# A change to a kernel

A Trainium2 kernel in Tile. Each change is traced through the code before it is run; then its result is given, and at the end why.

## The inputs

From the reference program:

~~~python
D_MODEL = 1024
BATCH = 1
SEQ = 256
DEPTH = 2
MIX_WIDTH = D_MODEL
CONV_WIDTH = MIX_WIDTH // 2
CONV_GROUPS = 4
CONV_WIN = 31
DN_WIDTH = MIX_WIDTH - CONV_WIDTH
DN_HEADS = 4
DN_HEAD_DIM = DN_WIDTH // DN_HEADS
SHORT_CONV = 4
CHUNK = 64
D_FF_DENSE = 2816
N_EXPERTS = 8
TOP_K = 2
D_FF_EXPERT = 3584
N_DENSE = (DEPTH + 1) // 2
N_MOE = DEPTH // 2
DEEPNORM_ALPHA = (2 * DEPTH) ** 0.25
DEEPNORM_BETA = (8 * DEPTH) ** -0.25
LN_EPS = 1e-5
RMS_EPS = 1e-6
L2_EPS = 1e-6
IN_SIZES = (CONV_WIDTH, CONV_WIDTH, DN_WIDTH, DN_WIDTH, DN_WIDTH, DN_WIDTH, DN_HEADS, DN_HEADS)
IN_COLS = sum(IN_SIZES)
IN_SPLITS = tuple(int(s) for s in np.cumsum(IN_SIZES)[:-1])
kernel_name = "hybrid_conformer_deltanet_deepnorm_moe"
_drawn_inputs = setup_inputs
def setup_inputs(seed: int = 0) -> dict:
    key = jax.random.key(seed)
    ks = jax.random.split(key, 24)
    f32 = jnp.float32
    nrm = lambda k, shape, scale: jax.random.normal(k, shape, f32) * scale
    dt = jnp.exp(jax.random.uniform(ks[8], (DEPTH, DN_HEADS), f32, np.log(1e-3), np.log(1e-1)))
    return {
        "x": nrm(ks[0], (BATCH, SEQ, D_MODEL), 1.0),
        "w_in": nrm(ks[1], (DEPTH, D_MODEL, IN_COLS), D_MODEL ** -0.5),
        "conv_dw_w": nrm(ks[2], (DEPTH, CONV_WIN, CONV_WIDTH), CONV_WIN ** -0.5),
        "conv_dw_b": nrm(ks[3], (DEPTH, CONV_WIDTH), 0.02),
        "conv_ln_g": 1.0 + nrm(ks[4], (DEPTH, CONV_WIDTH), 0.02),
        "conv_ln_b": nrm(ks[5], (DEPTH, CONV_WIDTH), 0.02),
        "short_conv_w": nrm(ks[6], (DEPTH, SHORT_CONV, 3 * DN_WIDTH), SHORT_CONV ** -0.5),
        "a_log": jnp.log(jax.random.uniform(ks[7], (DEPTH, DN_HEADS), f32, 1.0, 16.0)),
        "dt_bias": dt + jnp.log(-jnp.expm1(-dt)),
        "out_norm_g": 1.0 + nrm(ks[9], (DEPTH, DN_HEAD_DIM), 0.02),
        "w_out": nrm(ks[10], (DEPTH, MIX_WIDTH, D_MODEL), MIX_WIDTH ** -0.5 * DEEPNORM_BETA),
        "ln_mix_g": 1.0 + nrm(ks[11], (DEPTH, D_MODEL), 0.02),
        "ln_mix_b": nrm(ks[12], (DEPTH, D_MODEL), 0.02),
        "ffn_w_gate": nrm(ks[13], (N_DENSE, D_MODEL, D_FF_DENSE), D_MODEL ** -0.5),
        "ffn_w_up": nrm(ks[14], (N_DENSE, D_MODEL, D_FF_DENSE), D_MODEL ** -0.5),
        "ffn_w_down": nrm(ks[15], (N_DENSE, D_FF_DENSE, D_MODEL), D_FF_DENSE ** -0.5 * DEEPNORM_BETA),
        "router_w": nrm(ks[16], (N_MOE, D_MODEL, N_EXPERTS), D_MODEL ** -0.5),
        "moe_w_gate": nrm(ks[17], (N_MOE, N_EXPERTS, D_MODEL, D_FF_EXPERT), D_MODEL ** -0.5),
        "moe_w_up": nrm(ks[18], (N_MOE, N_EXPERTS, D_MODEL, D_FF_EXPERT), D_MODEL ** -0.5),
        "moe_w_down": nrm(ks[19], (N_MOE, N_EXPERTS, D_FF_EXPERT, D_MODEL), D_FF_EXPERT ** -0.5 * DEEPNORM_BETA),
        "ln_ffn_g": 1.0 + nrm(ks[20], (DEPTH, D_MODEL), 0.02),
        "ln_ffn_b": nrm(ks[21], (DEPTH, D_MODEL), 0.02),
    }
def setup_inputs(seed=0):
    import zlib
    import numpy as np
    out = dict(_drawn_inputs(seed))
    spreads = {}
    factors = {'conv_dw_b': 4.045, 'conv_ln_g': 5.105, 'conv_ln_b': 5.693, 'out_norm_g': 8.0}
    for name, (base, spread) in spreads.items():
        noise = np.random.default_rng([zlib.crc32(name.encode()), seed]).standard_normal(out[name].shape)
        drawn = base * np.exp(spread * noise) if base else spread * noise
        out[name] = __import__('jax').numpy.asarray(drawn.astype(out[name].dtype))
    for name, factor in factors.items():
        out[name] = (out[name] * factor).astype(out[name].dtype)
    return out
~~~

## The kernel

This version passes the check below. Parts that the changes do not touch are left out, as marked.

~~~python
from contextlib import ExitStack
import concourse.bass as bass
import concourse.tile as tile
from concourse import mybir
from concourse._compat import with_exitstack
F32 = mybir.dt.float32
F32R = mybir.dt.float32r
BF16 = mybir.dt.bfloat16
I32 = mybir.dt.int32
U32 = mybir.dt.uint32
AF = mybir.ActivationFunctionType
OP = mybir.AluOpType
PSUM = bass.MemoryType.PSUM
P = 128
T = 256
D = 1024
KD = 8
NH = 4
CT = 4
CW = 31
NE = 8
FF = 2816
# ... lines 23 to 31 stand in the diff
HL_BUFS = 4
C_ID, C_TRIU, C_STRIU, C_IOTA, C_NEGA, C_NEGL, C_MASK = 0, 128, 256, 384, 512, 640, 768
C_B16 = C_MASK + 128 * len(LEVELS)
C_M16, C_EYE4, C_N = C_B16 + 128, C_B16 + 256, C_B16 + 384
S_DWW, S_DWB, S_LNG, S_LNB, S_SCW, S_ALOG, S_DTB = 0, 124, 128, 132, 136, 184, 188
S_N = 192
@with_exitstack
def tile_hybrid_trunk(ctx: ExitStack, tc: tile.TileContext, A: dict, out: bass.AP, stop=None):
    nc = tc.nc
    pe, act, dve, pool = nc.tensor, nc.scalar, nc.vector, nc.gpsimd
    const = ctx.enter_context(tc.tile_pool(name="const", bufs=1))
    stream = ctx.enter_context(tc.tile_pool(name="stream", bufs=2))
# ... lines 44 to 60 stand in the diff
    maskb = const.tile([P, len(LEVELS) + 3, P], BF16, name="maskb")
    dve.tensor_copy(maskb, cst[:, C_MASK:].rearrange("p (a c) -> p a c", c=P))
    mask = [maskb[:, i] for i in range(len(LEVELS))]
    b16, m16, eye4 = [maskb[:, len(LEVELS) + i] for i in range(3)]
    ident_a = const.tile([P, P], F32, name="ident_a")
    dve.tensor_scalar(ident_a, ident, ALPHA, None, op0=OP.mult)
# ... lines 67 to 70 left out
    eps6 = const.tile([P, 1], F32, name="eps6")
    dve.memset(eps6, 1e-6)
    identb = const.tile([P, P], BF16, name="identb")
    dve.tensor_copy(identb, ident)
    negm = const.tile([P, 2, NH, P], BF16, name="negm")
    for i, c in enumerate((C_NEGA, C_NEGL)):
# ... lines 77 to 85 stand in the diff
        dve.tensor_copy(h, src)
        dve.tensor_tensor(l, src, h.bitcast(F32), op=OP.subtract)
        return h, l
    wlh, wll = split_small("wlog", wlog[:, 0:2], [P, 2, KD, 32])
    rwt = const.tile([P, KD, NE], F32, name="rwt")
    dve.tensor_copy(rwt, wlog[:, 2, :, 0:NE])
    dwh = const.tile([P, 2, CT * CW], F32, name="dwh")
    dve.tensor_scalar(dwh, small[:, :, S_DWW:S_DWW + CT * CW], 0.5, None, op0=OP.mult)
    nega = const.tile([P, 2, NH], F32, name="nega")
    act.activation(nega, small[:, :, S_ALOG:S_ALOG + NH], AF.Exp)
    dve.tensor_scalar(nega, nega, -1.0, None, op0=OP.mult)
# ... lines 97 to 102 stand in the diff
            raw = stream.tile([P, 2048], F32, name="raw", bufs=RAW_BUFS)
# ... lines 104 to 109 stand in the diff
        act.activation(hi, src, AF.Copy)
        eng.tensor_tensor(low, src, hi.bitcast(F32), op=OP.subtract)
        return hi, low
    def halves(ap, eng):
        raw = load_w(ap)
        for i in range(2):
            yield i, *split_half(raw, i, eng)
    def rsqrt(v, n, tag):
# ... lines 118 to 120 left out
        dve.tensor_scalar(y.bitcast(I32), t.bitcast(I32), -1.0, float(0x5F3759DF), op0=OP.mult, op1=OP.add)
        for _ in range(3):
            dve.tensor_tensor(t, y, y, op=OP.mult)
            dve.scalar_tensor_tensor(t, t, -0.5, v, op0=OP.mult, op1=OP.mult)
            dve.scalar_tensor_tensor(y, t, 1.5, y, op0=OP.add, op1=OP.mult)
# ... lines 126 to 130 left out
    def load_gb(g, b, l, own=None):
        if own is None:
            t = stream.tile([P, 2, D], F32, name="lngb", tag="raw", bufs=RAW_BUFS)
        else:
            t = own.tile([P, 2, D], F32, name="lngb", tag="xTh")
        for i, s in enumerate((g, b)):
            nc.sync.dma_start(t[:, i], bass.AP(tensor=s.tensor, offset=s.offset + l * D, ap=[[0, P], [1, D]]))
        return t
    def residual(tb, rs):
        for n in range(2):
            pe.matmul(rs[n], ident_a, xs[:, tb, n * 512:(n + 1) * 512], start=True, stop=False, skip_group_check=True)
    def token_ln(tb, rs, gb, psum, last=None, split=True):
        st = tiny.tile([P, 2, 6], F32, name="ln_st")
        for n in range(2):
            dve.bn_stats(st[:, n], rs[n])
        mv = tiny.tile([P, 2], F32, name="ln_mv")
        dve.bn_aggr(mv, st)
        v = tiny.tile([P, 1], F32, name="ln_v")
        dve.tensor_scalar(v, mv[:, 1:2], 1e-5, None, op0=OP.add)
        rstd = rsqrt(v, 1, "1")
        for hf in range(2):
            hs = slice(hf * 512, (hf + 1) * 512)
# ... lines 153 to 158 left out
            for k in range(4):
                pe.transpose(pt[:, k], xs[:, tb, (hf * 4 + k) * P:(hf * 4 + k + 1) * P], ident)
            dst = (slice(None), slice(hf * 4, hf * 4 + 4), slice(tb * P, tb * P + P))
            if not split:
                if hf:
                    dve.tensor_copy(hold["xTf"][dst], pt)
                else:
                    act.activation(hold["xTf"][dst], pt, AF.Copy)
                continue
            act.activation(xTh[dst], pt, AF.Copy)
            dve.tensor_tensor(xTl[dst], pt, xTh[dst].bitcast(F32), op=OP.subtract)
    def rowlogits(pl_, psum, wh, wl, name):
        pl = psum.tile([32, T], F32, name="sm")
        for k in range(KD):
            prod3(pl, wh[:, k], wl[:, k], xTh[:, k], xTl[:, k], k == 0, k == KD - 1)
        ls = pl_.tile([32, T], F32, name=name + "_ls")
        dve.tensor_copy(ls, pl)
        pt = psum.tile([P, 2, 32], F32, name="sm")
        for tb in range(2):
            pe.transpose(pt[:, tb], ls[:, tb * P:(tb + 1) * P], ident[:32, :32])
# ... lines 179 to 181 left out
    def mixer(l):
        with ExitStack() as late, tc.tile_pool(name="mixps", bufs=1, space=PSUM) as psum_:
# ... lines 184 to 186 left out
            class mx:
                @staticmethod
                def tile(shape, dt, name, tag=None, bufs=1):
                    tag = tag or name
                    return (mb if tag in ("Lm", "kT", "vT", "cv", "cp", "cvar") else ma).tile(shape, dt, name=name, tag=tag, bufs=bufs)
            class PS:
                @staticmethod
                def tile(shape, dt, name):
                    name = {"tr": "sm"}.get(name, name)
                    return psum_.tile(shape, dt, name=name, bufs={"mm": 2, "sm": 4, "ca": 2}[name])
            psum = PS
            sm_ = small[:, l]
            NI = 2 * NH
            def bc(m, n=NI):
# ... lines 201 to 207 stand in the diff
                            prod3(pp[:, m], hi[:, c], lo[:, c], xTh[:, k], xTl[:, k], k == 0 and m == 0, k == KD - 1)
                return pp
            hp = mx.tile([P, CT, T + CW - 1], F32, name="hp")
            dve.memset(hp[:, :, 0:CW - 1], 0.0)
            def glu(half, g):
                pg = inproj(g)
                sg = mx.tile([P, 2, T], F32, name="sg", tag="scacc", bufs=2)
                act.activation(sg, pg, AF.Tanh, scale=0.5)
                pv = inproj(g + 1)
                dve.scalar_tensor_tensor(hp[:, 2 * half:2 * half + 2, CW - 1:], sg, 1.0, pv, op0=OP.add, op1=OP.mult)
            def shortconv(g, base, dst):
                for half in range(2):
                    acc = mx.tile([P, 2, T], F32, name="scacc", bufs=2)
                    pp = inproj(g + half)
                    for m in range(2):
                        c = 2 * half + m
                        w = sm_[:, S_SCW + 4 * (base + c):S_SCW + 4 * (base + c) + 4]
                        act.activation(acc[:, m], pp[:, m], AF.Copy, scale=w[:, 3:4])
                        for s in (1, 2, 3):
                            dve.scalar_tensor_tensor(acc[:, m, s:], pp[:, m, :T - s], w[:, 3 - s:4 - s], acc[:, m, s:],
                                                     op0=OP.mult, op1=OP.add)
                    act.activation(dst[:, 2 * half:2 * half + 2], acc, AF.Silu)
            def logit_chain():
                lg = rowlogits(mx, psum, wlh[:, l], wll[:, l], "lg")
                eb = mx.tile([P, 2, NH], F32, name="eb")
                ab = mx.tile([P, 2, NH], F32, name="ab")
                ax = mx.tile([P, 2, NH], F32, name="ax")
                ea = mx.tile([P, 2, NH], F32, name="ea")
                act.activation(eb, lg[:, :, 0:NH], AF.Exp, scale=-1.0)
                dve.tensor_tensor(ab, lg[:, :, NH:2 * NH], sm_[:, None, S_DTB:S_DTB + NH].to_broadcast([P, 2, NH]), op=OP.add)
                dve.scalar_tensor_tensor(ax, ab, -1.0, ab, op0=OP.mult, op1=OP.max)
                act.activation(ea, ax, AF.Exp, scale=-1.0)
                uu = mx.tile([P, 2, 2, NH], F32, name="uu")
                dve.tensor_scalar(uu[:, 0], eb, 1.0, None, op0=OP.add)
                dve.tensor_scalar(uu[:, 1], ea, 1.0, None, op0=OP.add)
                lu = mx.tile([P, 2, 2, NH], F32, name="lu")
                act.activation(lu, uu, AF.Ln)
                ru = mx.tile([P, 2, 2, NH], F32, name="ru")
                dve.reciprocal(ru, uu)
                cr = mx.tile([P, 2, NH], F32, name="cr")
                dve.scalar_tensor_tensor(cr, uu[:, 1], -1.0, ea, op0=OP.add, op1=OP.subtract)
                dve.tensor_tensor(cr, cr, ru[:, 1], op=OP.mult)
                sp = mx.tile([P, 2, NH], F32, name="sp")
                dve.scalar_tensor_tensor(sp, ab, 0.0, lu[:, 1], op0=OP.max, op1=OP.add)
                dve.tensor_tensor(sp, sp, cr, op=OP.subtract)
                gg = mx.tile([P, 2, NH], F32, name="gg")
                dve.tensor_tensor(gg, sp, nega[:, l][:, None, :].to_broadcast([P, 2, NH]), op=OP.mult)
                pgc = psum.tile([P, 2, 2, NH], F32, name="sm")
                pe.matmul(pgc[:, 0], triu, gg, start=True, stop=True)
                pe.matmul(pgc[:, 1], ones, gg, start=True, stop=True)
                gc = mx.tile([P, 2, 2, NH], F32, name="gc")
                dve.tensor_copy(gc, pgc)
                return ru[:, 0], lu[:, 0], gc[:, 0], gc[:, 1]
# ... lines 261 to 290 stand in the diff
                for h in range(NH):
                    pe.matmul(pd[:, h], col[:, tb, h:h + 1].to_broadcast([P, P]), ident, start=False, stop=(h == NH - 1))
                dec = mx.tile([P, NH, P], F32, name="dec", bufs=2)
# ... lines 294 to 358 stand in the diff
                dec = decay(tb, 0, gcum, bA)
                pk = psum.tile([P, NH, P], F32, name="sm")
                for h in range(NH):
                    pe.matmul(pk[:, h], kT[:, h, ts], qT[:, h, ts], start=True, stop=True)
                dve.tensor_tensor(attnT[:, tb], dec, pk, op=OP.mult)
            peg = psum.tile([P, NH, P], F32, name="sm")
            for h in range(NH):
                pe.transpose(peg[:, h], gcum[:, 1, h:h + 1].to_broadcast([P, P]), ident)
            qg = mx.tile([P, NH, P], F32, name="qg")
            act.activation(qg, peg, AF.Exp)
            pool.tensor_tensor(qg, qT[:, :, P:], qg, op=OP.mult)
            bK = mx.tile([P, NH], F32, name="bK")
            dve.tensor_tensor(bK, bA[:, 0], glast[:, 0], op=OP.add)
# ... lines 372 to 374 left out
            act.activation(sB, bL[:, 1], AF.Exp)
            dve.tensor_scalar(sB, sB, -1.0, None, op0=OP.mult)
            ssq = mx.tile([P, 2, NH], F32, name="ssq")
            junk2 = mx.tile([P, NH, P], F32, name="junk2", tag="dec", bufs=2)
            for tb in range(2):
                pt = psum.tile([P, NH, P], F32, name="sm")
                for h in range(NH):
                    pe.transpose(pt[:, h], qT[:, h, tb * P:(tb + 1) * P], ident)
                    act.activation(junk2[:, h], pt[:, h], AF.Square, accum_out=ssq[:, tb, h:h + 1])
            dve.tensor_scalar(ssq, ssq, P * 1e-6, P * 1e-12, op0=OP.mult, op1=OP.add)
            vb = mx.tile([P, 2, NH, P], F32, name="vb")
            kd = mx.tile([P, NH, P], F32, name="kd")
            for tb in range(2):
                pt = psum.tile([P, NH, P], F32, name="sm")
                for h in range(NH):
                    pe.transpose(pt[:, h], vT[:, h, tb * P:(tb + 1) * P], ident)
                dve.tensor_tensor(vb[:, tb], pt, beta[:, tb][:, :, None].to_broadcast([P, NH, P]), op=OP.mult)
            pt = psum.tile([P, NH, P], F32, name="sm")
            for h in range(NH):
                pe.transpose(pt[:, h], kT[:, h, 0:P], ident)
            dve.tensor_tensor(kd, pt, sK[:, :, None].to_broadcast([P, NH, P]), op=OP.mult)
            yTh, yTl = [[mx.tile([P, CT, T], F32R, name=n, tag=t, bufs=2 if t == "Lm" else 1) for t in ts]
                        for n, ts in (("yTh", ("Lm", "kT")), ("yTl", ("Lm", "vT")))]
            zg = mx.tile([P, 2, NH, P], F32, name="zg", tag="qT")
            def gate_out(tb, po):
                oss = mx.tile([P, NH], F32, name="oss", bufs=2)
                oq = mx.tile([P, NH, P], F32, name="oq", tag="dec", bufs=2)
                for h in range(NH):
                    act.activation(oq[:, h], po[:, h], AF.Square, accum_out=oss[:, h:h + 1])
                dve.scalar_tensor_tensor(oss, oss, 1.0 / P, ssq[:, tb], op0=OP.mult, op1=OP.add)
                fac = rsqrt(oss, NH, "4")
                o = mx.tile([P, NH, P], F32, name="o", tag="dec", bufs=2)
                pt = psum.tile([P, NH, P], F32, name="sm")
                for h in range(NH):
                    dve.scalar_tensor_tensor(o[:, h], po[:, h], fac[:, h:h + 1], zg[:, tb, h], op0=OP.mult, op1=OP.mult)
                    pe.transpose(pt[:, h], o[:, h], ident)
                dst = (slice(None), slice(None), slice(tb * P, (tb + 1) * P))
                act.activation(yTh[1][dst], pt, AF.Copy)
                dve.tensor_tensor(yTl[1][dst], pt, yTh[1][dst].bitcast(F32), op=OP.subtract)
            u = mx.tile([P, 2, NH, P], F32, name="u", tag="Dm")
            SX = mx.tile([P, 2, NH, P], F32, name="SX", tag="X")
            S1, X2 = SX[:, 0], SX[:, 1]
            pu = psum.tile([P, NH, P], F32, name="sm")
            for h in range(NH):
                pe.matmul(pu[:, h], Em[:, h], vb[:, 0, h], start=True, stop=True)
            act.activation(u[:, 0], pu, AF.Copy)
            pS = psum.tile([P, NH, P], F32, name="sm")
            for h in range(NH):
                pe.matmul(pS[:, h], kd[:, h], u[:, 0, h], start=True, stop=True)
            act.activation(S1, pS, AF.Copy)
            px = psum.tile([P, NH, P], F32, name="sm")
            for h in range(NH):
                pe.matmul(px[:, h], kT[:, h, P:], S1[:, h], start=True, stop=True)
            for h in range(NH):
                dve.scalar_tensor_tensor(X2[:, h], px[:, h], sB[:, h:h + 1], vb[:, 1, h], op0=OP.mult, op1=OP.add)
            pu = psum.tile([P, NH, P], F32, name="sm")
            for h in range(NH):
                pe.matmul(pu[:, h], Em[:, NH + h], X2[:, h], start=True, stop=True)
# ... lines 433 to 439 stand in the diff
                            ts = slice(tb * P, (tb + 1) * P)
                            prod3(pz[tb].rearrange("p h c -> p (h c)"), xTh[:, k, ts], xTl[:, k, ts], hi[:, c], lo[:, c],
                                  k == 0, k == KD - 1)
            for tb in range(2):
                act.activation(zg[:, tb], pz[tb], AF.Silu)
                pool.tensor_tensor(zg[:, tb], zg[:, tb], ong[:, l][:, None, :].to_broadcast([P, NH, P]), op=OP.mult)
            po0 = psum.tile([P, NH, P], F32, name="sm")
# ... lines 447 to 449 left out
            po1 = psum.tile([P, NH, P], F32, name="sm")
            for h in range(NH):
                pe.matmul(po1[:, h], qg[:, h], S1[:, h], start=True, stop=False)
                pe.matmul(po1[:, h], attnT[:, 1, h], u[:, 1, h], start=False, stop=True)
            gate_out(1, po1)
            cv = mx.tile([P, CT, T], F32, name="cv")
            cp = mx.tile([P, CT, T], F32, name="cp")
# ... lines 457 to 474 stand in the diff
            pm = psum.tile([P, T], F32, name="sm")
            for c in range(CT):
                pe.matmul(pm, onesm, cv[:, c], start=(c == 0), stop=(c == CT - 1))
            dve.tensor_tensor(cv, cv, pm[:, None, :].to_broadcast([P, CT, T]), op=OP.subtract)
            csq = mx.tile([P, CT, T], F32, name="csq", tag="cp")
            act.activation(csq, cv, AF.Square)
            pvv = psum.tile([P, 2], F32, name="sm")
# ... lines 482 to 485 left out
            dve.tensor_scalar(cvar, pvv, 1e-5, None, op0=OP.add)
            crs = rsqrt(cvar, 2, "2")
            prb = psum.tile([P, T], F32, name="sm")
            for tb in range(2):
                pe.transpose(prb[:, tb * P:(tb + 1) * P], crs[:, tb:tb + 1].to_broadcast([P, P]), ident)
            dve.tensor_tensor(cv, cv, prb[:, None, :].to_broadcast([P, CT, T]), op=OP.mult)
            for c in range(CT):
                act.activation(cv[:, c], cv[:, c], AF.Silu, scale=sm_[:, S_LNG + c:S_LNG + c + 1],
                               bias=sm_[:, S_LNB + c:S_LNB + c + 1])
            act.activation(yTh[0], cv, AF.Copy)
            dve.tensor_tensor(yTl[0], cv, yTh[0].bitcast(F32), op=OP.subtract)
            early.close()
            if l:
                hold["extra"] = ctx.enter_context(tc.tile_pool(name="pre", bufs=1))
            py = [psum.tile([P, 512], F32, name=n) for n in ("mm", "mm", "ca", "ca")]
            for tb in range(2):
                residual(tb, py[2 * tb:2 * tb + 2])
            def oproj(k, hi, lo, tb, n):
                yk = (1 - k // CT) if DN_FIRST else k // CT
                ts, c = slice(tb * P, (tb + 1) * P), slice(n * 512, (n + 1) * 512)
# ... lines 506 to 512 stand in the diff
                    for tb in range(2):
                        for n in range(2):
                            oproj(2 * g + hf, hi, lo, tb, n)
            gb = load_gb(A["ln_mix_g"], A["ln_mix_b"], l)
            if l:
                hold["xTf"] = acts.tile([P, KD, T], F32, name="xTf", tag="xTh")
            for tb in range(2):
                for n in range(2):
                    for k, hi, lo in tail:
                        oproj(k, hi, lo, tb, n)
                token_ln(tb, py[2 * tb:2 * tb + 2], gb, psum, split=l == 0)
    def ffn(l):
        with tc.tile_pool(name="ffn", bufs=2) as fx, tc.tile_pool(name="ffnps", bufs=1, space=PSUM) as psum_:
            class PS:
                @staticmethod
                def tile(shape, dt, name):
                    return psum_.tile(shape, dt, name=name, bufs={"gu": 3, "y": 4, "tr": 1}[name])
            psum = PS
            NF = FF // P
            py = [psum.tile([P, 512], F32, name="y") for _ in range(4)]
            for tb in range(2):
                residual(tb, py[2 * tb:2 * tb + 2])
# ... lines 535 to 541 stand in the diff
                            prod3(pp[:, m], hi[:, c], lo[:, c], xTh[:, k], xTl[:, k], k == 0 and m == 0, k == KD - 1)
                sg = fx.tile([P, T], F32, name="sg")
                act.activation(sg, pp[:, 0], AF.Silu)
                dve.tensor_tensor(sg, sg, pp[:, 1], op=OP.mult)
                if f % 2 == 0:
                    hT["h"] = fx.tile([P, 2, T], F32R, name="hTh")
                    hT["l"] = fx.tile([P, 2, T], F32R, name="hTl")
                h, lo_ = hT["h"][:, f % 2], hT["l"][:, f % 2]
                act.activation(h, sg, AF.Copy)
                pool.tensor_tensor(lo_, sg, h.bitcast(F32), op=OP.subtract)
                return hT["h"], hT["l"]
            def down(kk, hi, lo, h, lo_, tb, n, last):
                ts, c = slice(tb * P, (tb + 1) * P), slice(n * 512, (n + 1) * 512)
                prod3(py[2 * tb + n], h[:, kk, ts], lo_[:, kk, ts], hi[:, c], lo[:, c], False, last)
            NG = NF // 2
            hs = []
            for g in range(NG):
# ... lines 559 to 569 stand in the diff
                    for i, t in enumerate(tail):
                        down(*t, tb, n, i == 3)
                token_ln(tb, py[2 * tb:2 * tb + 2], gb, psum)
    def moe(l):
        with tc.tile_pool(name="moe", bufs=1) as ex, tc.tile_pool(name="moeps", bufs=1, space=PSUM) as psum_:
            class PS:
                @staticmethod
                def tile(shape, dt, name):
                    return psum_.tile(shape, dt, name=name, bufs={"gu": 4, "y": 2, "sm": 2}[name])
            psum = PS
            xTf = hold["xTf"]
            lg = psum.tile([P, 2, NE], F32, name="sm")
            pp = psum.tile([P, 3, NE], F32, name="sm")
# ... lines 583 to 588 left out
            for tb in range(2):
# ... lines 590 to 594 left out
                for j in range(2):
                    dve.tensor_tensor(sel2[:, j, tb], iota[:, 0:NE], ixf[:, tb, j:j + 1].to_broadcast([P, NE]), op=OP.is_equal)
                dve.tensor_tensor(sel[:, tb], sel2[:, 0, tb], sel2[:, 1, tb], op=OP.add)
# ... lines 598 to 600 left out
                dve.tensor_scalar(posm[:, tb], sel[:, tb], -1e4, 1e4, op0=OP.mult, op1=OP.add)
                dve.tensor_tensor(posm[:, tb], posm[:, tb], pp[:, tb], op=OP.add)
# ... lines 603 to 608 left out
            def gates():
                dve.tensor_tensor(dv, mx8[:, :, 1], mx8[:, :, 0], op=OP.subtract)
# ... lines 611 to 621 left out
            acc = acts.tile([P, 2, D], F32, name="macc", tag="xTl")
            dve.tensor_scalar(acc, xs, ALPHA, None, op0=OP.mult)
            def onehot(e, base):
                pm = ex.tile([P, 2, P], F32, name="pm", bufs=2)
                for tb in range(2):
                    if base:
                        dve.tensor_scalar(pm[:, tb], iota, float(base), posm[:, tb, e:e + 1], op0=OP.add, op1=OP.is_equal)
# ... lines 629 to 631 left out
            def combine(e, pm, ysl):
                pt = psum.tile([P, 2, P], F32, name="sm")
                for tb in range(2):
                    pe.transpose(pt[:, tb], pm[:, tb], ident)
                pmT = ex.tile([P, 2, P], F32, name="pmT", bufs=2)
                dve.tensor_copy(pmT, pt)
                for tb in range(2):
                    for n in range(2):
                        pc = psum.tile([P, 512], F32, name="sm")
                        ns = slice(n * 512, (n + 1) * 512)
                        pe.matmul(pc, pmT[:, tb], ysl[:, ns], start=True, stop=True)
                        dve.scalar_tensor_tensor(acc[:, tb, ns], pc, comb[:, tb, e:e + 1], acc[:, tb, ns], op0=OP.mult, op1=OP.add)
            def dispatch(e):
# ... lines 645 to 647 left out
                for hf in range(2):
                    pt = psum.tile([P, 4, P], F32, name="sm")
                    for tb in range(2):
                        for k in range(4):
                            pe.matmul(pt[:, k], xs[:, tb, (hf * 4 + k) * P:(hf * 4 + k + 1) * P], pm[:, tb],
                                      start=(tb == 0 and k == 0), stop=(tb == 1), skip_group_check=True)
                    s = slice(hf * 4, hf * 4 + 4)
                    act.activation(xh[:, s], pt, AF.Copy)
                    dve.tensor_tensor(xl[:, s], pt, xh[:, s].bitcast(F32), op=OP.subtract)
                return pm, xh, xl
            NJ = FE // 512
            def gateup(e, j, xh, xl, between):
                pg = psum.tile([P, 512], F32, name="gu")
                pu = psum.tile([P, 512], F32, name="gu")
                for kh in range(2):
# ... lines 663 to 669 stand in the diff
                h = ex.tile([P, 512], F32, name="h", bufs=2)
                act.activation(h, pg, AF.Silu)
                dve.tensor_tensor(h, h, pu, op=OP.mult)
                return h
            def turn(h):
                pt = psum.tile([P, 4, P], F32, name="sm")
                for k in range(4):
                    pe.transpose(pt[:, k], h[:, k * P:(k + 1) * P], ident)
                hh = ex.tile([P, 4, P], F32R, name="hh", bufs=2)
                hl = ex.tile([P, 4, P], F32R, name="hl", bufs=2)
                act.activation(hh, pt, AF.Copy)
                dve.tensor_tensor(hl, pt, hh.bitcast(F32), op=OP.subtract)
# ... lines 682 to 688 stand in the diff
                                  j == 0 and kh == 0 and kk == 0, j == NJ - 1 and kh == 1 and kk == 1)
            def finish(e, pm, py):
                ysl = ex.tile([P, D], F32, name="ysl", bufs=1)
                for n in range(2):
                    act.activation(ysl[:, n * 512:(n + 1) * 512], py[n], AF.Copy)
# ... lines 694 to 701 left out
            def do_down():
                e, j, hh, hl = pend
                if j == 0:
                    ys[e] = [psum.tile([P, 512], F32, name="y") for _ in range(2)]
# ... lines 706 to 717 left out
            gb = load_gb(A["ln_ffn_g"], A["ln_ffn_b"], l, acts)
            del hold["extra"]
            rv = nc.values_load(cnti[0:1, 0:1], min_val=0, max_val=T)
            with tc.If(rv > P):
                for e in range(NE):
                    pm = onehot(e, P)
                    xe = ex.tile([P, KD, P], F32, name="xef", tag="xeh", bufs=2)
                    for hf in range(2):
                        pt = psum.tile([P, 4, P], F32, name="sm")
                        for k in range(4):
                            for tb in range(2):
                                pe.matmul(pt[:, k], xs[:, tb, (hf * 4 + k) * P:(hf * 4 + k + 1) * P], pm[:, tb], start=(tb == 0), stop=(tb == 1))
                        act.activation(xe[:, hf * 4:hf * 4 + 4], pt, AF.Copy)
                    py = [psum.tile([P, 512], F32, name="y") for _ in range(2)]
                    for j in range(NJ):
                        pg = psum.tile([P, 512], F32, name="gu")
                        pu = psum.tile([P, 512], F32, name="gu")
                        for kh in range(2):
                            for w, pp in (("mg", pg), ("mu", pu)):
                                raw = load_w(A[w][e, j, kh])
# ... lines 738 to 743 left out
                        pt = psum.tile([P, 4, P], F32, name="sm")
# ... lines 745 to 748 left out
                        for kh in range(2):
                            raw = load_w(A["md"][e, j, kh])
# ... lines 751 to 759 left out
        for tb in range(2):
# ... lines 761 to 771 left out
def layout(inputs):
# ... lines 773 to 776 left out
    A = {}
# ... lines 778 to 796 left out
        A[n] = c(g[s][0].reshape(NE, 2, 4, P, FE // 512, 512).transpose(0, 4, 1, 3, 2, 5).reshape(NE, FE // 512, 2, P, 2048))
    A["md"] = c(g["moe_w_down"][0].reshape(NE, FE // 512, 2, 2, P, D).transpose(0, 1, 2, 4, 3, 5).reshape(NE, FE // 512, 2, P, 2048))
    sm = np.zeros((P, 2, S_N), np.float32)
# ... lines 800 to 808 left out
        A[n] = c(g[n])
    r = np.arange(P)
    p, f = r[:, None], r[None, :]
    cs = np.zeros((P, C_N), np.float32)
# ... lines 813 to 836 left out
~~~

## The check

Each version is built for the chip and then run in the instruction-level simulator with its race detector on. The run must end, and the outputs must be finite and agree with the reference within bounds. A version can fail by a data race, a semaphore race, a deadlock, NaN or inf, wrong values, a read of memory that it has not written, or a refusal by the build. The simulator fills memory that was never written with NaN and refuses most reads of bytes that still belong to an earlier tile. Tile gives a tile its slot at its first write; tiles of one tag take their slots in the order in which the code first writes them, while other ready work may be reordered; a deadlock over slots is found when the kernel is built. The race detector takes semaphore waits and drains, with what follows from them, as order. Queue order serves between TensorE's matmuls and transposes, except in the row-tile case below; on another engine it does not order a compute instruction's write after an earlier compute instruction's read, whatever the distance. It also counts as data races, when nothing orders them, two engines on one PSUM bank and 32-partition quadrant, reads included; two matmuls from different row tiles of one tiling mode into one bank and quadrant; and two Pool instructions in which different Q7 cores both read or both write the same 16 partitions, the cores being counted from each operand's start partition. A wait on an engine's compute instruction covers its earlier compute instructions. Most reads of SBUF or PSUM bytes last written under another tensor's name are refused, padding included.

## Change 1, to the kernel above

~~~diff
--- before.py
+++ after.py
@@ -23,9 +23,9 @@
 FE = 3584
 ALPHA = 4.0 ** 0.25
 LEVELS = (16, 32, 64)
-NPOOL = 12
-LO_DVE = (0, 1)
-C_FIRST = True
+NPOOL = ((12, 12), (12, 12))
+ORDER = (("c0", "log", "k", "kk", "inv", "q", "c1", "v"),) * 2
+LO = ("DDPPPPPPPPPPPPPP", "DDPPPPPPPPPPPPPP")
 DN_FIRST = True
 RAW_BUFS = 7
 RAW2 = 5
@@ -44,17 +44,15 @@
     acts = ctx.enter_context(tc.tile_pool(name="acts", bufs=1))
     tiny = ctx.enter_context(tc.tile_pool(name="tiny", bufs=2))
     xT = stream.tile([P, KD, T], F32, name="xT", tag="raw", bufs=RAW_BUFS)
-    nc.sync.dma_start(xT, A["xt"])
+    for i in range(2):
+        nc.sync.dma_start(xT[:, 4 * i:4 * i + 4], A["xt"][:, 4 * i:4 * i + 4])
     cst = stream.tile([P, C_N], F32, name="cst", tag="raw", bufs=RAW_BUFS)
-    nc.scalar.dma_start(cst, A["cst"])
     small = const.tile([P, 2, S_N], F32, name="small")
-    nc.scalar.dma_start(small, A["small"])
     wlog = stream.tile([P, 3, KD, 32], F32, name="wlog", tag="raw", bufs=RAW_BUFS)
-    nc.scalar.dma_start(wlog, A["wlog"])
     xs = acts.tile([P, 2, D], F32, name="xs")
-    nc.scalar.dma_start(xs, A["x"])
     ong = const.tile([P, 2, P], F32, name="ong")
-    nc.scalar.dma_start(ong, bass.AP(tensor=A["on_g"].tensor, offset=A["on_g"].offset, ap=[[0, P], [P, 2], [1, P]]))
+    hold = {"later": {1: [(wlog, A["wlog"])], 2: [(small, A["small"]), (cst, A["cst"])],
+                      6: [(ong, bass.AP(tensor=A["on_g"].tensor, offset=A["on_g"].offset, ap=[[0, P], [P, 2], [1, P]])), (xs, A["x"])]}}
     keep = const.tile([P, 4, P], F32, name="keep")
     dve.tensor_copy(keep, cst[:, 0:4 * P].rearrange("p (a c) -> p a c", a=4))
     ident, triu, striu, iota = [keep[:, i] for i in range(4)]
@@ -77,9 +75,10 @@
         dve.tensor_copy(negm[:, i], cst[:, c:c + P][:, None, :].to_broadcast([P, NH, P]))
     xTh = acts.tile([P, KD, T], F32R, name="xTh")
     xTl = acts.tile([P, KD, T], F32R, name="xTl")
-    hold = {}
-    act.activation(xTh, xT, AF.Copy)
-    dve.tensor_tensor(xTl, xT, xTh.bitcast(F32), op=OP.subtract)
+    for i in range(2):
+        s = slice(4 * i, 4 * i + 4)
+        act.activation(xTh[:, s], xT[:, s], AF.Copy)
+        dve.tensor_tensor(xTl[:, s], xT[:, s], xTh[:, s].bitcast(F32), op=OP.subtract)
     def split_small(name, src, shape):
         h = const.tile(shape, F32R, name=name + "h")
         l = const.tile(shape, F32R, name=name + "l")
@@ -97,6 +96,8 @@
     def load_w(ap):
         n = hold.get("count", 0)
         hold["count"] = n + 1
+        for dst, src in hold["later"].pop(n, ()):
+            nc.sync.dma_start(dst, src)
         if "extra" in hold and n % (RAW_BUFS + RAW2) >= RAW_BUFS:
             raw = hold["extra"].tile([P, 2048], F32, name="raw2", bufs=RAW2)
         else:
@@ -104,6 +105,7 @@
         nc.sync.dma_start(raw, ap)
         return raw
     def split_half(raw, i, eng):
+        eng = pool if eng == "P" or (eng == "M" and i) else dve
         hi = stream.tile([P, 1024], F32R, name="whi", bufs=HL_BUFS)
         low = stream.tile([P, 1024], F32R, name="wlo", bufs=HL_BUFS)
         src = raw[:, i * 1024:(i + 1) * 1024]
@@ -201,7 +203,7 @@
                 return m[:, None, :].to_broadcast([P, n, P])
             def inproj(g):
                 pp = psum.tile([P, 2, T], F32, name="mm")
-                for hf, hi, lo in halves(A["win"][l, g], dve if g in LO_DVE else pool):
+                for hf, hi, lo in halves(A["win"][l, g], LO[l][g]):
                     for m in range(2):
                         for kk in range(4):
                             k, c = 4 * hf + kk, slice(kk * 256 + m * P, kk * 256 + (m + 1) * P)
@@ -261,30 +263,14 @@
             kT = mx.tile([P, NH, T], F32, name="kT")
             qT = mx.tile([P, NH, T], F32, name="qT")
             vT = mx.tile([P, NH, T], F32, name="vT")
-            if C_FIRST:
-                glu(0, 0)
-            beta, lnu, gcum, glast = logit_chain()
-            shortconv(4, 4, kT)
             L = mx.tile([P, 2, NH, P], F32, name="L")
             ssk = mx.tile([P, 2, NH], F32, name="ssk")
-            junk = mx.tile([P, NH, P], F32, name="junk", tag="dec", bufs=2)
-            pks = []
-            for tb in range(2):
-                ts = slice(tb * P, (tb + 1) * P)
-                pk = psum.tile([P, NH, P], F32, name="sm")
-                for h in range(NH):
-                    pe.matmul(pk[:, h], kT[:, h, ts], kT[:, h, ts], start=True, stop=True)
-                    dve.scalar_tensor_tensor(junk[:, h], pk[:, h], 1.0, ident, op0=OP.mult, op1=OP.mult,
-                                             accum_out=ssk[:, tb, h:h + 1])
-                pks.append(pk)
             lrk = mx.tile([P, 2, NH], F32, name="lrk")
-            act.activation(lrk, ssk, AF.Ln, bias=eps6)
-            dve.tensor_scalar(lrk, lrk, -0.5, None, op0=OP.mult)
             bA = mx.tile([P, 2, NH], F32, name="bA")
-            dve.tensor_tensor(bA, lrk, gcum, op=OP.subtract)
             bL = mx.tile([P, 2, NH], F32, name="bL")
-            dve.tensor_tensor(bL, lrk, gcum, op=OP.add)
-            dve.tensor_tensor(bL, bL, lnu, op=OP.subtract)
+            Dm = mx.tile([P, NI, P], F32, name="Dm")
+            Em = mx.tile([P, NI, P], F32, name="Em")
+            Lf = L.rearrange("p a h c -> p (a h) c")
             def decay(tb, which, col, bias):
                 pd = psum.tile([P, NH, P], F32, name="sm")
                 pe.matmul(pd, identb, negm[:, which], start=True, stop=False)
@@ -294,65 +280,83 @@
                 for h in range(NH):
                     act.activation(dec[:, h], pd[:, h], AF.Exp, bias=bias[:, tb, h:h + 1])
                 return dec
-            for tb in range(2):
-                dve.tensor_tensor(L[:, tb], decay(tb, 1, bA, bL), pks[tb], op=OP.mult)
-            Lf = L.rearrange("p a h c -> p (a h) c")
-            Dm = mx.tile([P, NI, P], F32, name="Dm")
-            Em = mx.tile([P, NI, P], F32, name="Em")
-            Lx = mx.tile([P, NI, P], F32, name="X")
-            dve.tensor_tensor(Lx, Lf, bc(m16), op=OP.mult)
-            Lp = mx.tile([P, 16, NI], F32, name="Lp")
-            dve.tensor_reduce(Lp.rearrange("p j i -> p i j"), Lx.rearrange("p i (b j) -> p i j b", j=16),
-                              axis=mybir.AxisListType.X, op=OP.add)
-            Ld = mx.tile([P, 16, NI, 4], F32, name="Ld", tag="dec", bufs=2)
-            dve.tensor_copy(Ld, Lp[:, :, :, None].to_broadcast([P, 16, NI, 4]))
-            W = mx.tile([P, 16, 2, 16], F32, name="W", tag="dec", bufs=2)
-            dve.transpose(W.rearrange("p j b r -> p (j b r)"), Ld.rearrange("p j i x -> p (j i x)"))
-            Tt = mx.tile([P, 4, 2, 16], F32, name="Tt")
-            dve.tensor_copy(Tt, eye4.rearrange("p (n b r) -> p n b r", n=4, b=2))
-            tm = mx.tile([P, 4, 2, 16], F32, name="tm")
-            for r in range(15):
-                n = 15 - r
-                dve.tensor_tensor(tm[:, :, :, :n], W[:, r, :, r + 1:][:, None].to_broadcast([P, 4, 2, n]),
-                                  Tt[:, :, :, r:r + 1].to_broadcast([P, 4, 2, n]), op=OP.mult)
-                dve.tensor_tensor(Tt[:, :, :, r + 1:], Tt[:, :, :, r + 1:], tm[:, :, :, :n], op=OP.subtract)
-            Dt = mx.tile([P, 4, 32], F32, name="Dt")
-            dve.transpose(Dt.rearrange("p n x -> p (n x)"), Tt.rearrange("p n b r -> p (n b r)"))
-            Dp = mx.tile([P, NI, 16], F32, name="Dp")
-            dve.tensor_copy(Dp.rearrange("p i (x n) -> p (i x) n", n=4), Dt.rearrange("p n x -> p x n"))
-            dve.tensor_tensor(Dm.rearrange("p i (b n) -> p i b n", b=8), Dp[:, :, None, :].to_broadcast([P, NI, 8, 16]),
-                              b16.rearrange("p (b n) -> p b n", b=8)[:, None].to_broadcast([P, NI, 8, 16]), op=OP.mult)
-            for tb in range(2):
-                pt = psum.tile([P, NH, P], F32, name="sm")
-                for h in range(NH):
-                    pe.transpose(pt[:, h], Dm[:, tb * NH + h], ident)
-                act.activation(Em[:, tb * NH:(tb + 1) * NH], pt, AF.Copy)
-            for lev in range(3):
-                last = lev == 2
-                Lm = mx.tile([P, NI, P], F32, name="Lm", bufs=2)
-                pool.tensor_tensor(Lm, Lf, bc(mask[lev]), op=OP.mult)
-                X = mx.tile([P, NI, P], F32, name="X")
+            st = {}
+            def logits():
+                st["log"] = logit_chain()
+            def keys():
+                _, lnu, gcum, _ = st["log"]
+                junk = mx.tile([P, NH, P], F32, name="junk", tag="dec", bufs=2)
+                pks = []
                 for tb in range(2):
-                    hs = range(tb * NH, (tb + 1) * NH)
-                    hsl = slice(tb * NH, (tb + 1) * NH)
-                    px = psum.tile([P, NH, P], F32, name="sm")
-                    for i in hs:
-                        pe.matmul(px[:, i % NH], Lm[:, i], Em[:, i], start=True, stop=True)
-                    dve.tensor_tensor(X[:, hsl], bc(ident, NH), px, op=OP.subtract)
-                    pe_ = psum.tile([P, NH, P], F32, name="sm")
-                    for i in hs:
-                        pe.matmul(pe_[:, i % NH], Dm[:, i], X[:, i], start=True, stop=True)
-                    act.activation(Em[:, hsl], pe_, AF.Copy)
-                    if not last:
-                        pd = psum.tile([P, NH, P], F32, name="sm")
+                    ts = slice(tb * P, (tb + 1) * P)
+                    pk = psum.tile([P, NH, P], F32, name="sm")
+                    for h in range(NH):
+                        pe.matmul(pk[:, h], kT[:, h, ts], kT[:, h, ts], start=True, stop=True)
+                        dve.scalar_tensor_tensor(junk[:, h], pk[:, h], 1.0, ident, op0=OP.mult, op1=OP.mult,
+                                                 accum_out=ssk[:, tb, h:h + 1])
+                    pks.append(pk)
+                act.activation(lrk, ssk, AF.Ln, bias=eps6)
+                dve.tensor_scalar(lrk, lrk, -0.5, None, op0=OP.mult)
+                dve.tensor_tensor(bA, lrk, gcum, op=OP.subtract)
+                dve.tensor_tensor(bL, lrk, gcum, op=OP.add)
+                dve.tensor_tensor(bL, bL, lnu, op=OP.subtract)
+                for tb in range(2):
+                    dve.tensor_tensor(L[:, tb], decay(tb, 1, bA, bL), pks[tb], op=OP.mult)
+            def inverse():
+                Lx = mx.tile([P, NI, P], F32, name="X")
+                dve.tensor_tensor(Lx, Lf, bc(m16), op=OP.mult)
+                Lp = mx.tile([P, 16, NI], F32, name="Lp")
+                dve.tensor_reduce(Lp.rearrange("p j i -> p i j"), Lx.rearrange("p i (b j) -> p i j b", j=16),
+                                  axis=mybir.AxisListType.X, op=OP.add)
+                Ld = mx.tile([P, 16, NI, 4], F32, name="Ld", tag="dec", bufs=2)
+                dve.tensor_copy(Ld, Lp[:, :, :, None].to_broadcast([P, 16, NI, 4]))
+                W = mx.tile([P, 16, 2, 16], F32, name="W", tag="dec", bufs=2)
+                dve.transpose(W.rearrange("p j b r -> p (j b r)"), Ld.rearrange("p j i x -> p (j i x)"))
+                Tt = mx.tile([P, 4, 2, 16], F32, name="Tt")
+                dve.tensor_copy(Tt, eye4.rearrange("p (n b r) -> p n b r", n=4, b=2))
+                tm = mx.tile([P, 4, 2, 16], F32, name="tm")
+                for r in range(15):
+                    n = 15 - r
+                    dve.tensor_tensor(tm[:, :, :, :n], W[:, r, :, r + 1:][:, None].to_broadcast([P, 4, 2, n]),
+                                      Tt[:, :, :, r:r + 1].to_broadcast([P, 4, 2, n]), op=OP.mult)
+                    dve.tensor_tensor(Tt[:, :, :, r + 1:], Tt[:, :, :, r + 1:], tm[:, :, :, :n], op=OP.subtract)
+                Dt = mx.tile([P, 4, 32], F32, name="Dt")
+                dve.transpose(Dt.rearrange("p n x -> p (n x)"), Tt.rearrange("p n b r -> p (n b r)"))
+                Dp = mx.tile([P, NI, 16], F32, name="Dp")
+                dve.tensor_copy(Dp.rearrange("p i (x n) -> p (i x) n", n=4), Dt.rearrange("p n x -> p x n"))
+                dve.tensor_tensor(Dm.rearrange("p i (b n) -> p i b n", b=8), Dp[:, :, None, :].to_broadcast([P, NI, 8, 16]),
+                                  b16.rearrange("p (b n) -> p b n", b=8)[:, None].to_broadcast([P, NI, 8, 16]), op=OP.mult)
+                for tb in range(2):
+                    pt = psum.tile([P, NH, P], F32, name="sm")
+                    for h in range(NH):
+                        pe.transpose(pt[:, h], Dm[:, tb * NH + h], ident)
+                    act.activation(Em[:, tb * NH:(tb + 1) * NH], pt, AF.Copy)
+                for lev in range(3):
+                    last = lev == 2
+                    Lm = mx.tile([P, NI, P], F32, name="Lm", bufs=2)
+                    pool.tensor_tensor(Lm, Lf, bc(mask[lev]), op=OP.mult)
+                    X = mx.tile([P, NI, P], F32, name="X")
+                    for tb in range(2):
+                        hs = range(tb * NH, (tb + 1) * NH)
+                        hsl = slice(tb * NH, (tb + 1) * NH)
+                        px = psum.tile([P, NH, P], F32, name="sm")
                         for i in hs:
-                            pe.matmul(pd[:, i % NH], X[:, i], Dm[:, i], start=True, stop=True)
-                        act.activation(Dm[:, hsl], pd, AF.Copy)
-            if not C_FIRST:
-                glu(0, 0)
-            shortconv(6, 0, qT)
-            glu(1, 2)
-            shortconv(8, 8, vT)
+                            pe.matmul(px[:, i % NH], Lm[:, i], Em[:, i], start=True, stop=True)
+                        dve.tensor_tensor(X[:, hsl], bc(ident, NH), px, op=OP.subtract)
+                        pe_ = psum.tile([P, NH, P], F32, name="sm")
+                        for i in hs:
+                            pe.matmul(pe_[:, i % NH], Dm[:, i], X[:, i], start=True, stop=True)
+                        act.activation(Em[:, hsl], pe_, AF.Copy)
+                        if not last:
+                            pd = psum.tile([P, NH, P], F32, name="sm")
+                            for i in hs:
+                                pe.matmul(pd[:, i % NH], X[:, i], Dm[:, i], start=True, stop=True)
+                            act.activation(Dm[:, hsl], pd, AF.Copy)
+            todo = {"c0": lambda: glu(0, 0), "c1": lambda: glu(1, 2), "k": lambda: shortconv(4, 4, kT), "q": lambda: shortconv(6, 0, qT),
+                    "v": lambda: shortconv(8, 8, vT), "log": logits, "kk": keys, "inv": inverse}
+            for step in ORDER[l]:
+                todo[step]()
+            beta, lnu, gcum, glast = st["log"]
             attnT = mx.tile([P, 2, NH, P], F32, name="attnT", tag="L")
             for tb in range(2):
                 ts = slice(tb * P, (tb + 1) * P)
@@ -433,7 +437,7 @@
             act.activation(u[:, 1], pu, AF.Copy)
             pz = [psum.tile([P, NH, P], F32, name="mm") for _ in range(2)]
             for g in range(2):
-                for hf, hi, lo in halves(A["win"][l, 10 + g], pool):
+                for hf, hi, lo in halves(A["win"][l, 10 + g], LO[l][10 + g]):
                     for kk in range(2):
                         k, c = 4 * g + 2 * hf + kk, slice(kk * 512, (kk + 1) * 512)
                         for tb in range(2):
@@ -457,18 +461,19 @@
             for half in range(2):
                 ca = psum.tile([P, 2, T], F32, name="ca")
                 cs = slice(2 * half, 2 * half + 2)
-                for j in range(CW - NPOOL, CW):
-                    pr = cp[:, cs] if j == CW - NPOOL else mx.tile([P, 2, T], F32, name="pr", bufs=2)
+                NP = NPOOL[l][half]
+                for j in range(CW - NP, CW):
+                    pr = cp[:, cs] if j == CW - NP else mx.tile([P, 2, T], F32, name="pr", bufs=2)
                     for m in range(2):
                         c = 2 * half + m
                         act.activation(pr[:, m], hp[:, c, j:j + T], AF.Copy, scale=dwh[:, l, c * CW + j:c * CW + j + 1])
-                    if j > CW - NPOOL:
+                    if j > CW - NP:
                         pool.tensor_tensor(cp[:, cs], cp[:, cs], pr, op=OP.add)
                 for m in range(2):
                     c = 2 * half + m
                     dve.tensor_scalar(ca[:, m], hp[:, c, 0:T], dwh[:, l, c * CW:c * CW + 1], sm_[:, S_DWB + c:S_DWB + c + 1],
                                       op0=OP.mult, op1=OP.add)
-                    for j in range(1, CW - NPOOL):
+                    for j in range(1, CW - NP):
                         dve.scalar_tensor_tensor(ca[:, m], hp[:, c, j:j + T], dwh[:, l, c * CW + j:c * CW + j + 1], ca[:, m],
                                                  op0=OP.mult, op1=OP.add)
                 dve.tensor_tensor(cv[:, cs], ca, cp[:, cs], op=OP.add)
@@ -506,7 +511,7 @@
                 prod3(py[2 * tb + n], yTh[yk][:, k % CT, ts], yTl[yk][:, k % CT, ts], hi[:, c], lo[:, c], False, k == KD - 1)
             tail = []
             for g in range(4):
-                for hf, hi, lo in halves(A["wout"][l, g], pool):
+                for hf, hi, lo in halves(A["wout"][l, g], LO[l][12 + g]):
                     if g >= 2:
                         tail.append((2 * g + hf, hi, lo))
                         continue
@@ -535,7 +540,7 @@
             hT = {}
             def gateup(f):
                 pp = psum.tile([P, 2, T], F32, name="gu")
-                for hf, hi, lo in halves(A["fgu"][f], dve):
+                for hf, hi, lo in halves(A["fgu"][f], "D" if f else "P"):
                     for m in range(2):
                         for kk in range(4):
                             k, c = 4 * hf + kk, slice(kk * 256 + m * P, kk * 256 + (m + 1) * P)
@@ -559,11 +564,11 @@
                 gateup(2 * g)
                 hs.append(gateup(2 * g + 1))
                 if 1 <= g < NG - 1:
-                    for kk, hi, lo in halves(A["fdn"][g - 1], dve):
+                    for kk, hi, lo in halves(A["fdn"][g - 1], "D"):
                         for tb in range(2):
                             for n in range(2):
                                 down(kk, hi, lo, *hs[g - 1], tb, n, False)
-            tail = [(kk, hi, lo, *hs[g]) for g in (NG - 2, NG - 1) for kk, hi, lo in halves(A["fdn"][g], dve)]
+            tail = [(kk, hi, lo, *hs[g]) for g in (NG - 2, NG - 1) for kk, hi, lo in halves(A["fdn"][g], "D")]
             gb = load_gb(A["ln_ffn_g"], A["ln_ffn_b"], l)
             for tb in range(2):
                 for n in range(2):
@@ -663,7 +668,7 @@
                     if kh:
                         between()
                     for w, pp in (("mg", pg), ("mu", pu)):
-                        for hf, hi, lo in halves(A[w][e, j, kh], dve):
+                        for hf, hi, lo in halves(A[w][e, j, kh], "D" if e or j or kh else "P"):
                             for kk in range(2):
                                 k, c = kh * 4 + hf * 2 + kk, slice(kk * 512, (kk + 1) * 512)
                                 prod3(pp, xh[:, k], xl[:, k], hi[:, c], lo[:, c], k == 0, k == KD - 1)
@@ -682,7 +687,7 @@
                 return hh, hl
             def down(e, j, hh, hl, py):
                 for kh in range(2):
-                    for kk, hi, lo in halves(A["md"][e, j, kh], dve):
+                    for kk, hi, lo in halves(A["md"][e, j, kh], "D"):
                         for n in range(2):
                             c = slice(n * 512, (n + 1) * 512)
                             prod3(py[n], hh[:, kh * 2 + kk], hl[:, kh * 2 + kk], hi[:, c], lo[:, c],
~~~

### Trace

1. Hunks in diff order.
 - Constants: `NPOOL` becomes `((12, 12), (12, 12))`, `ORDER` is new, and `LO` (two 16-letter strings) replaces `LO_DVE`. `C_FIRST` goes.
 - Setup: `xT` loads in two DMAs. The DMAs of `cst`, `small`, `wlog`, `xs` and `ong` are removed and become entries of `hold["later"]` under keys 1, 2 and 6.
 - `xTh`/`xTl` are split in two halves, and `hold = {}` goes.
 - `load_w` pops `hold["later"]` at count n and issues those DMAs on the sync queue.
 - `split_half` maps "P", "M" or "D" to an engine.
 - `inproj` takes `LO[l][g]`.
 - The mixer body is regrouped into `logits`, `keys`, `inverse` and `todo`, run by `ORDER[l]`. Tags `dec`, `X`, `Lm` and PSUM tags `sm`, `mm` are touched.
 - z projection, convolution and output projection: `LO[l][10 + g]`, `NP` and `LO[l][12 + g]`.
 - ffn and moe: strings are passed instead of engines, with "P" for the first pieces.

2. Constants. `LO[l][g]` is indexed by 0 to 9 in `inproj`, 10 and 11 in z, and 12 to 15 in the output projection. Each string is DD plus fourteen P, 16 letters, so index 15 exists. Letters 0 and 1 give dve, the rest pool, which matches the old `dve if g in LO_DVE else pool` and `pool`. In `split_half`, `eng == "P"` gives `pool` and "D" falls through to `dve`. Every printed caller of `halves` is converted to a string. Lines 738 to 743 and 751 to 759 are left out, so a direct call of `split_half` there cannot be judged.

3. `xT` in halves. DMA 0 writes `xT[:, 0:4]` and DMA 1 writes `xT[:, 4:8]`. The two ACT copies and two DVE subtractions read 0:4 and then 4:8. All eight k planes are written before they are read, in program order. `pool` is not used here, and the bitcast read of `xTh[:, s]` follows its own ACT write. Closed by `s = slice(4 * i, 4 * i + 4)` for i = 0, 1.

4. Deferred loads: who writes `cst` before its first read? In the old code `nc.scalar.dma_start(cst, A["cst"])` stood ahead of the reader. In the new code the tile is only named, and the pair `(cst, A["cst"])` is stored in a Python dict, which issues nothing. The next printed instruction is `dve.tensor_copy(keep, cst[:, 0:4 * P]...)`. It is traced at once, with no write of `cst` traced before it.

5. When does the write come? The only printed place that issues it is `for dst, src in hold["later"].pop(n, ())` in `load_w`, which is first defined further down and first called from `inproj` inside `mixer`. First trips by hand with `ORDER[0]` starting "c0":
 - `glu(0, 0)` calls `inproj(0)`, n = 0. `pop(0)` gives the empty tuple and the raw weight is loaded.
 - `inproj(1)`, n = 1: the `wlog` DMA is issued.
 - "log" loads no weight.
 - "k" calls `inproj(4)`, n = 2: the DMAs of `small` and `cst` are issued.
 - `inproj(5)`, n = 3, nothing. "kk" and "inv" load none. "q" gives n = 4 and 5. "c1" calls `inproj(2)`, n = 6: `ong` and `xs`.

 So the write of `cst` is traced after `keep`, `maskb`, `ident_a`, `identb` and `negm` have all been formed from it.

6. Could dependency tracking turn the late DMA into a producer of the early copy? Dependencies are taken from accesses in the order in which instructions are traced. For a read traced first and a write traced later, the edge is write after read: the DMA waits for the copy, not the reverse. Reordering of ready work keeps that edge. Every schedule therefore reads first.

7. The same question for the other tiles.
 - `small` is read by `dve.tensor_scalar(dwh, small[:, :, S_DWW:...])` and `act.activation(nega, small[...], AF.Exp)`. Both stand in the setup, and the DMA comes at n = 2. `small` is also read in `logit_chain` through `sm_[:, None, S_DTB:...]`, still before n = 2.
 - `wlog` is read by `split_small("wlog", wlog[:, 0:2], ...)` and by the `rwt` copy, and its DMA comes at n = 1. Also too late.
 - `ong` is read in the z gate, after n = 6. In order.
 - `xs` is first read by `residual` in the output projection of layer 0, also after n = 6. In order.

 Three of the five tiles are consumed before they are filled.

8. What do those reads meet? `small` is a `const` tile with one buffer, and nothing wrote its bytes under that name. `cst` and `wlog` have tag `raw`, whose slot comes at the first write, and no write precedes the reads. The bytes were never written: NaN if they are read at all, and by the check a read of unwritten memory. Whether the builder objects earlier to a tile read before it has a slot, the Trainium skill does not say. The printed fact is the unwritten read.

9. Regrouped mixer. "c0", "log", "k", "kk", "inv", "q", "c1", "v" is the old order with `C_FIRST` true: glu(0,0), logits, shortconv(4), keys, inverse, shortconv(6), glu(1,2), shortconv(8). `Dm` and `Em` are named earlier but first written in `inverse`, so their slot order is unchanged. `keys` reads `st["log"]`, filled by the step before it. `beta`, `lnu`, `gcum` and `glast` are unpacked before `attnT` and `bK` use them. The local `st` in `token_ln` is a separate name. Closed by `beta, lnu, gcum, glast = st["log"]`.

10. Convolution. NP = 12: the Pool part takes j = 19 to 30, its first trip writing `cp[:, cs]` and the rest adding. DVE takes j = 0, then 1 to 18. That makes 31 taps, as before. The test `j > CW - NP` is 19, the same bound.

11. ffn and moe. For f = 0 the subtraction moves to Pool: `eng.tensor_tensor(low, src, hi.bitcast(F32), ...)` has all operands in SBUF, legal for GpSimd. In moe only e = j = kh = 0 takes "P", again on SBUF tiles. `hi` and `low` are written before their matmuls as before.

12. Weighing. Steps 4 to 8 give a fault on every schedule: the setup reads of `cst`, `small` and `wlog` are traced before any write of them. It is met at `keep`, before any weight is multiplied. NaN in `ident` and the other constants would follow downstream, and a builder refusal or a stall over the missing slot is a lesser possibility. The other hunks preserve behaviour. The forecast is a failure by a read of memory never written.

Verdict before the run: it reads memory that it has not written, or goes out of bounds (chance of passing: 3 in 100).

### Result

The version read memory that it had not written, or went out of bounds.

~~~text
RuntimeError: Attempt to read data for sbuf tensor cst_70 (id: 7) accessed memory that's uninitialized
~~~

## Trying a fix

Steps 4 and 5 found this fault: `cst_70` is `cst`, read by the copy into `keep` before any DMA. Step 7 names `small` and `wlog` too. All three need writes traced ahead of their setup readers; `ong` and `xs` may stay deferred.

~~~diff
--- before.py
+++ after.py
@@ -52,6 +52,7 @@
     xs = acts.tile([P, 2, D], F32, name="xs")
     ong = const.tile([P, 2, P], F32, name="ong")
-    hold = {"later": {1: [(wlog, A["wlog"])], 2: [(small, A["small"]), (cst, A["cst"])],
-                      6: [(ong, bass.AP(tensor=A["on_g"].tensor, offset=A["on_g"].offset, ap=[[0, P], [P, 2], [1, P]])), (xs, A["x"])]}}
+    for dst, src in ((wlog, A["wlog"]), (small, A["small"]), (cst, A["cst"])):
+        nc.sync.dma_start(dst, src)
+    hold = {"later": {6: [(ong, bass.AP(tensor=A["on_g"].tensor, offset=A["on_g"].offset, ap=[[0, P], [P, 2], [1, P]])), (xs, A["x"])]}}
     keep = const.tile([P, 4, P], F32, name="keep")
     dve.tensor_copy(keep, cst[:, 0:4 * P].rearrange("p (a c) -> p a c", a=4))
~~~

The three DMAs are now traced before `keep`, `dwh`, `nega` and the `wlog` split, so each reader waits for its data. Tag `raw` first writes `xT`, `wlog`, `cst`, three of seven slots, all released by setup readers. `ong` and `xs` arrive at count 6, ahead of every printed reader. The remaining risk is an early reader in a left-out line or a fault in the regrouped mixer, whose order matches the old one. Chance of passing: 90 in 100.

The patched version passed the check.

The run confirms that writes of `wlog`, `small` and `cst` traced in the setup cure the fault; it was not run on a chip. The cause's "before any DMA" is too wide: the two `xT` DMAs come earlier, and what that copy lacks is the DMA of `cst`. The patch gives up placing these three loads between weight loads. No hunk was proven alone.

## Why change 1 failed

The deciding rule is the check's: a read of unwritten memory is refused. In this setup a write traced later waits for the earlier read and cannot feed it. Before the change the scalar-queue DMAs stood ahead of the setup readers of `cst`, `small` and `wlog`.

A chip would be harmed too (not run): by the code's order the constants would be formed from stale SBUF bytes.

The trace in hindsight. The forecast was right, by the true cause. Steps 4 to 6 decided it. One clause of step 9 is false, without effect on the verdict: `keys` reads `st["log"]`, which is filled two steps before it, with "k" between, and not by the step before it. The recount in step 5 holds: key 1 falls at `inproj(1)`, key 2 at `inproj(4)`, key 6 at `inproj(2)`. Step 7's three tiles hold, and the patched version has none of these faults.

Step 8 left open whether the builder would object first to a tile without a slot; the result settles that the read was caught as uninitialized data. Step 2 left the omitted MoE lines unjudged; the same lines stand in the patched version, which passed.

To carry over. When a change defers a load into a table or callback that a later call empties, find the place where the DMA is actually traced and compare it with every instruction that reads the tile, the setup's included. In Tile, outside run-time loops and critical sections, a write traced after a read does not feed that read.
